# A change to a kernel

A Trainium2 kernel in raw Bass. Each change is traced through the code before it is run; then its result is given, and at the end why.

## The inputs

From the reference program:

~~~python
D_MODEL = 1024
BATCH = 1
SEQ = 512
DEPTH = 2
CHUNK = 64
Q_BLOCK = 128
HEAD_DIM = 64
A_HEADS = D_MODEL // HEAD_DIM
A_KV_HEADS = 4
IDX_HEADS = 8
IDX_DIM = 64
TOPK_MAX = 256
B_HEADS = D_MODEL // HEAD_DIM
D_FF = 4 * D_MODEL
ROPE_THETA = 10000.0
EPS = 1e-6
N_A = DEPTH // 2
N_B = DEPTH - N_A
A_Q = A_HEADS * HEAD_DIM
A_KV = A_KV_HEADS * HEAD_DIM
A_QI = IDX_HEADS * IDX_DIM
A_IN = A_Q + 2 * A_KV + A_QI + IDX_DIM + IDX_HEADS
A_SPLITS = [A_Q, A_Q + A_KV, A_Q + 2 * A_KV, A_Q + 2 * A_KV + A_QI, A_Q + 2 * A_KV + A_QI + IDX_DIM]
B_QK = B_HEADS * HEAD_DIM
B_KV_IN = 2 * B_QK + B_HEADS
N_MIXERS = 2
N_ATTN_LAYERS = (DEPTH + N_MIXERS - 1) // N_MIXERS
N_GMLP_LAYERS = DEPTH // N_MIXERS
N_HEADS = D_MODEL // HEAD_DIM
N_KV_HEADS = N_HEADS // 4
KV_GROUP = N_HEADS // N_KV_HEADS
Q_WIDTH = N_HEADS * HEAD_DIM
KV_WIDTH = N_KV_HEADS * HEAD_DIM
QKV_WIDTH = Q_WIDTH + 2 * KV_WIDTH
ROPE_PAIRS_AXIS = HEAD_DIM // 4
GRID_W = 64
GMLP_FFN = 6 * D_MODEL
N_MOD = 6
def setup_inputs(seed=0):
    out = dict(first_inputs(seed))
    for name, value in second_inputs(seed + 1).items():
        if name != "x":
            out[name + "_2"] = value
    return out
def setup_inputs(seed=0):
    import zlib
    import numpy as np
    out = dict(_drawn_inputs(seed))
    spreads = {}
    factors = {'g_attn_a': 3.299,
     'g_kv': 8.0,
     'g_attn_b': 8.0,
     'g_mlp': 4.682,
     'g_final': 5.289,
     'norm1_g_2': 2.997,
     'attn_q_norm_g_2': 8.0,
     'attn_k_norm_g_2': 8.0,
     'gmlp_b_in_2': 63.414,
     'gmlp_ln_g_2': 40.637,
     'gmlp_ln_b_2': 200.0,
     'gmlp_b_s_2': 43.427,
     'norm2_g_2': 8.0}
    for name, (base, spread) in spreads.items():
        noise = np.random.default_rng([zlib.crc32(name.encode()), seed]).standard_normal(out[name].shape)
        drawn = base * np.exp(spread * noise) if base else spread * noise
        out[name] = __import__('jax').numpy.asarray(drawn.astype(out[name].dtype))
    for name, factor in factors.items():
        out[name] = (out[name] * factor).astype(out[name].dtype)
    return out
~~~

## The kernel

This version passes the check below. Parts that the changes do not touch are left out, as marked.

~~~python
from contextlib import ExitStack
import numpy as np
import concourse.bass as bass
from concourse import mybir
ALU = mybir.AluOpType
ACT_F = mybir.ActivationFunctionType
F32 = mybir.dt.float32
F32R = mybir.dt.float32r
P = 128
S = 512
D = 1024
NT = S // P
KC = D // P
UC = 256
# ... lines 15 to 19 left out
MLP_ORDER = (("u", 0), ("u", 1), ("d", 0), ("u", 2), ("d", 1), ("u", 3), ("d", 2), ("d", 3))
class Gemm:
    def __init__(self, unit, tile, widths, by_token):
        self.unit, self.tile, self.widths, self.by_token = unit, tile, widths, by_token
# ... lines 24 to 28 left out
        self.end = tile + self.tiles
def gemm_table():
# ... lines 31 to 38 left out
    table, unit, tile, ends = {}, 0, 2 * NT, []
    for name, cols, by_token in order:
        g = table[name] = Gemm(unit, tile, [min(UC, cols - c) for c in range(0, cols, UC)], by_token)
# ... lines 42 to 44 left out
        unit += len(g.widths)
    return table, ends
GEMM, UNIT_END = gemm_table()
LAST_TILE = GEMM["m3d3"].end
# ... lines 49 to 54 stand in the diff
    shared = sum(x in SHARED for x in before)
    return KC * len(before), KC * len(before) - 3 * shared, 3 * shared
def low_parts(f, c):
    _, dve, pool = fill_base(f)
    if f not in SHARED:
        return dve + c + 1, pool
    return dve + c + 1 - (c + 2) // 3, pool + (c + 2) // 3
def square_base(e):
    n = EVENTS.index(e)
    extra = int(n > EVENTS.index("m1"))
# ... lines 65 to 71 left out
    def wait_ge(self, sem, value):
        if self.met.get(sem.name, 0) < value:
            self.met[sem.name] = value
            self.engine.wait_ge(sem, value)
# ... lines 76 to 78 left out
def body(nc, ctx, t, consts, out):
    def sem(name):
        return ctx.enter_context(nc.semaphore(name))
    def sb(name, shape, dt=F32, stack=ctx):
        return stack.enter_context(nc.sbuf_tensor(name, shape, dt))
    bank = [ctx.enter_context(nc.psum_tensor(f"bank{i}", [P, 512], F32)) for i in range(8)]
    def fill_up():
        at = -(-nc.sbuf_base // 32) * 32
# ... lines 87 to 91 left out
    HT = sb("HT", [P, KC, S])
    Xhi, Xlo = sb("Xhi", [P, KC, S], F32R), sb("Xlo", [P, KC, S], F32R)
    raw = [sb(f"raw{i}", [P, KC, UC]) for i in range(2)]
    whi = [sb(f"whi{i}", [P, KC, UC], F32R) for i in range(2)]
    wlo = [sb(f"wlo{i}", [P, KC, UC], F32R) for i in range(2)]
    tmp = [sb(f"tmp{i}", [P, S]) for i in range(4)]
    held = [sb(f"held{i}", [P, S]) for i in range(3)]
    rstd = sb("rstd", [P, S])
# ... lines 100 to 112 left out
    VEC, row, vec_rows = {}, 0, []
    for names, src in (
        (("g_attn_a",), t["g_attn_a"][0]), (("g_kv",), t["g_kv"]), (("g_attn_b",), t["g_attn_b"][0]),
        (("g_mlp0", "g_mlp1"), t["g_mlp"]), (("g_final",), t["g_final"]), (("n1_0", "n1_1"), t["norm1_g_2"]),
        (("n2_0", "n2_1"), t["norm2_g_2"]), (("c",), t["c_2"][0]), (("b_in",), t["gmlp_b_in_2"][0, 0:3072]),
    ):
# ... lines 119 to 124 left out
    for name, src in (("qg", t["attn_q_norm_g_2"]), ("kg", t["attn_k_norm_g_2"])):
        for half in range(2):
            vec_rows.append((R1[row:row + 1, 64 * half:64 * half + 64], src))
        VEC[name] = V1[:, row:row + 1]
# ... lines 129 to 148 left out
    Hhi, Hlo, ada, gained = [], [], [], None
    with ExitStack() as region:
        Hhi = [sb(f"Hhi{i}", [P, KC, S], F32R, region) for i in range(2)]
        Hlo = [sb(f"Hlo{i}", [P, KC, S], F32R, region) for i in range(2)]
        ada = [sb(f"ada{i}", [P, KC, UC], F32, region) for i in range(2)]
        gained = sb("gained", [P, S], F32, region)
    with ExitStack() as region:
        QB, KB, VB = sb("QB", [P, KC, S], F32, region), sb("KB", [P, KC, S], F32, region), sb("VB", [P, NT, D], F32, region)
# ... lines 157 to 180 left out
    ident_in, gain_in, vec_in, const_in, rope_in = (sem(n) for n in ("ident_in", "gain_in", "vec_in", "const_in", "rope_in"))
    x_in = [sem(f"x_in{i}") for i in range(NT)]
    raw_in = [sem(f"raw_in{i}") for i in range(2)]
    ada_in = [sem(f"ada_in{i}") for i in range(2)]
    tsum_in, rowa_in, bs_in, ln_in = (sem(n) for n in ("tsum_in", "rowa_in", "bs_in", "ln_in"))
    ws_in = [sem(f"ws_in{i}") for i in range(2)]
    out_done = sem("out_done")
    hi_done, lo_done, ada_step, ada_sum, mod_set, gain_set = (
        sem(n) for n in ("hi_done", "lo_done", "ada_step", "ada_sum", "mod_set", "gain_set"))
    tile_done, copied, h_set = sem("tile_done"), sem("copied"), sem("h_set")
    half_done = sem("half_done")
# ... lines 192 to 197 stand in the diff
    held_in, rot_full, rot_sin, rot_cos, rot_sum, rot_sump, key_copy, wi_full, wi_set = (
        sem(n) for n in ("held_in", "rot_full", "rot_sin", "rot_cos", "rot_sum", "rot_sump", "key_copy", "wi_full", "wi_set"))
    idx_full, idx_relu, idx_acc, idx_wt, idx_add, sel_step = (sem(n) for n in ("idx_full", "idx_relu", "idx_acc", "idx_wt", "idx_add", "sel_step"))
    sc_full, sc_out, ex_done, rc_done, pn_dve, pn_pool, tr_full, tr_act, tr_dve, pv_done = (
        sem(n) for n in ("sc_full", "sc_out", "ex_done", "rc_done", "pn_dve", "pn_pool", "tr_full", "tr_act", "tr_dve", "pv_done"))
    c_set, f_full, f_in, lf_act, lf_dve, cs_full, cq_set, ck_set, mh_set = (
        sem(n) for n in ("c_set", "f_full", "f_in", "lf_act", "lf_dve", "cs_full", "cq_set", "ck_set", "mh_set"))
    up_q, h_hi, up_r, h_lo = (sem(n) for n in ("up_q", "h_hi", "up_r", "h_lo"))
    hn_full, hn_root, hn_rec, hn_out, qn_sum, qn_root, qn_set = (
        sem(n) for n in ("hn_full", "hn_root", "hn_rec", "hn_out", "qn_sum", "qn_root", "qn_set"))
    z_root, z_recip, z_rows = (sem(n) for n in ("z_root", "z_recip", "z_rows"))
    gv_add, gv_act, gv_stat, gv_root, vn_act, vn_dve, ws_full, ws_set, ln_full, sum_full, side_set = (
        sem(n) for n in ("gv_add", "gv_act", "gv_stat", "gv_root", "vn_act", "vn_dve", "ws_full", "ws_set", "ln_full", "sum_full", "side_set"))
    gu_in, mix_full, mix_r, mix_q, y_hi, y_lo, o_act, o_dve, o_full = (
        sem(n) for n in ("gu_in", "mix_full", "mix_r", "mix_q", "y_hi", "y_lo", "o_act", "o_dve", "o_full"))
    ada_after = {GEMM[f"m{m}u0"].unit + 2 + i: 24 * m + i for m in range(2) for i in range(24)}
    def unit_source(u):
        name = max((g for g in GEMM if GEMM[g].unit <= u), key=lambda g: GEMM[g].unit)
        i = u - GEMM[name].unit
        k, at, r0 = GEMM[name].widths[i], UC * i, 0
        if name[0] == "m":
            m, g = int(name[1]), int(name[3])
            up, down = (t["w_up"], t["w_down"]) if m < 2 else (t["mlp_w_in_2"], t["mlp_w_out_2"])
            w = (up if name[2] == "u" else down)[m % 2]
            at, r0 = (at + g * D, 0) if name[2] == "u" else (at, g * D)
        elif name[:2] == "gu":
            w, at = t["gmlp_w_in_2"][0], at + int(name[2]) * D
# ... lines 225 to 234 left out
        if GEMM[name].by_token == 2:
            at, r0 = at - UC * (i % 2), r0 + D // 2 * (i % 2)
            return w[r0:r0 + D // 2, at:at + 2 * UC].rearrange("(c p) n -> p c n", p=P), k
        return w[r0:r0 + D, at:at + k].rearrange("(c p) n -> p c n", p=P), k
    def freed_table():
        table, n = [], {"copied": 4, "h_set": 4, "held_in": 0, "up_q": 0, "gv_add": 0, "gu_in": 0}
        sems = {"copied": copied, "h_set": h_set, "held_in": held_in, "up_q": up_q, "gv_add": gv_add, "gu_in": gu_in}
        table += [(h_set if c % 2 else copied, c // 2 + 1) for c in range(KC)]
        for name, gm in GEMM.items():
# ... lines 244 to 248 left out
            if name[0] == "g":
                by = "gv_add" if name == "gv" else "gu_in" if name[1] == "u" else "h_set"
            if name == "oc":
                n["h_set"] += KC
# ... lines 253 to 256 left out
    HALVES = [g.unit + i for g in GEMM.values() if g.by_token == 2 for i in range(0, len(g.widths), 2)]
    def by_rows(x):
        return x[:].rearrange("p (c h) n -> p c (h n)", h=2)
# ... lines 260 to 265 stand in the diff
        return S if a == "c" else (i + 1) * P
    def turned_by(a, r):
        return 48 * ATT[a] + r - r // 4, 16 * ATT[a] + r // 4 + 1
    def mix_parts(j):
        first, last = (P * j) // 192, (P * j + P - 1) // 192
        return [(0, P, first)] if first == last else [(0, 64, first), (64, 64, last)]
# ... lines 272 to 278 left out
    ROT_C = {15 + n: what for n, what in enumerate((("q", 0), ("q", 1), ("k", 0), ("q", 2), ("k", 1), ("q", 3), ("q", 4), ("q", 5), ("q", 6), ("q", 7)))}
    ROT_C_AT = {what: r for r, what in ROT_C.items()}
    def rotated(r):
        if r < 15:
            return held[r % 3]
# ... lines 284 to 289 stand in the diff
    def tensor_program(pe):
        pe_until = Until(pe)
        def wait_unit_half(u, half):
            pe_until.wait_ge(lo_done, 2 * u + half + 1)
        def wait_chunk(f, c):
            dve, pool = low_parts(f, c)
            pe_until.wait_ge(x_lo, dve)
            if pool and f in SHARED:
                pe_until.wait_ge(x_lop, pool)
        def wait_high(f, c):
            pe_until.wait_ge(x_hi, fill_base(f)[0] + c + 1)
# ... lines 301 to 331 stand in the diff
                    rows = min(P, gm.widths[i] - j)
                    g = gm.tile + o
                    b = bank[g % 4]
                    wait_bank(g)
                    for c in range(KC):
                        if j == 0 and c % 4 == 0:
                            wait_unit_half(u, c // 4)
                        if o == 0:
                            chunk(c)
                        pe.matmul(b[0:rows, :], whi[s][:, c, j:j + rows], hi[:, c, :], start=(c == 0), stop=False)
                        pe.matmul(b[0:rows, :], whi[s][:, c, j:j + rows], lo[:, c, :], start=False, stop=False)
                        m = pe.matmul(b[0:rows, :], wlo[s][:, c, j:j + rows], hi[:, c, :], start=False, stop=(c == KC - 1))
                    m.then_inc(tile_done, 1)
                    if after:
                        after(o)
                    o += 1
        def tm(name, chunk, after=None):
# ... lines 349 to 368 left out
        def tm_wide(name, chunk, after=None, first=None):
            gm = GEMM[name]
            if first:
                s = gm.unit % 2
                hi, lo = by_rows(whi[s]), by_rows(wlo[s])
# ... lines 374 to 386 left out
            for i in range(int(first is not None), len(gm.widths)):
                u, half = gm.unit + i, i % 2
                s = u % 2
                hi, lo = by_rows(whi[s]), by_rows(wlo[s])
                for q in range(NT):
# ... lines 392 to 395 left out
                    for k in range(KC // 2):
# ... lines 397 to 403 left out
                        m = pe.matmul(b[:], Xlo[:, c, q * P:(q + 1) * P], hi[:, k, :], start=False, stop=(c == KC - 1))
                    if half:
                        m.then_inc(tile_done, 1)
                        if after:
                            after(o)
                if not half:
                    m.then_inc(half_done, 1)
        X = (Xhi, Xlo)
        def to_rows(b, col, done, blocks=range(NT)):
# ... lines 413 to 421 stand in the diff
                    pe.matmul(bank[6 + i // 2][:, 2 * k + i % 2:2 * k + i % 2 + 1], total[:, i * P:(i + 1) * P], mean[:],
                              start=(k == 0 and i % 2 == 0), stop=False, skip_group_check=True)
            for h in range(2):
                if h:
                    pe_until.wait_ge(sq_done, done + KC * both)
                else:
                    pe_until.wait_ge(sq_half, half_base(e) + both)
                for k in range(both):
                    last = held[(both * (KC - 2) + k) % 3]
                    for i in (2 * h, 2 * h + 1):
# ... lines 432 to 439 stand in the diff
                pe_until.wait_ge(held_in, r + 1)
# ... lines 441 to 563 left out
        for i in range(4):
            wait_bank(GEMM["va"].end + i)
        attend("a",
               lambda h, i: QA[64 * (h % 2):64 * (h % 2) + 64, h // 2, i * P:(i + 1) * P],
# ... lines 568 to 574 stand in the diff
                if k:
                    pe_until.wait_ge(mod_set, k)
# ... lines 577 to 579 left out
            def after(stage, o):
                tile = 8 * stage + o
                if m < 2 and tile >= 4 and tile % 2 == 0 and tile // 2 - 2 < 24:
                    ada_sums(24 * m + tile // 2 - 2)
# ... lines 584 to 595 stand in the diff
                pe_until.wait_ge(*freed(GEMM["fb"].tile))
# ... lines 597 to 599 left out
            if o != 3:
# ... lines 601 to 607 stand in the diff
        tm_wide("vb", lambda c: wait_chunk("kv", c), after_vb)
        fm("qb", X, lambda c: wait_chunk("qb", c), first=lambda c: wait_high("qb", c))
        pe_until.wait_ge(cq_set, 2)
        pe_until.wait_ge(ck_set, 2)
        for i in range(4):
            wait_bank(GEMM["qb"].end + i)
        attend("b",
               lambda h, i: QB[64 * (h % 2):64 * (h % 2) + 64, h // 2, i * P:(i + 1) * P],
# ... lines 616 to 623 stand in the diff
            pe.matmul(bank[6 + n][:], head_mean[:], KS[n][:], start=True, stop=True).then_inc(hn_full, 1)
        def query_means(c):
# ... lines 626 to 628 left out
            for i in range(NT):
                m = pe.matmul(bank[6][:, 16 * i + 2 * c:16 * i + 2 * c + 2], tmp[c % 2][:, i * P:(i + 1) * P], head_mean[:, 0:P:64], start=True, stop=True)
# ... lines 631 to 645 left out
        fm("qc", X, lambda c: wait_chunk("c", c), after_qc)
# ... lines 647 to 653 left out
        for i in range(4):
            wait_bank(GEMM["vc"].end + i)
        attend("c",
               lambda h, i: QC[64 * (h % 2):64 * (h % 2) + 64, h // 2, i * P:(i + 1) * P],
# ... lines 658 to 665 stand in the diff
                k = (o - 5) // 4
# ... lines 667 to 669 left out
                for g in range(4):
                    m = pe.transpose(bank[4 + k % 2][:, g * P:(g + 1) * P], tmp[k % 2][:, g * P:(g + 1) * P], ident[:])
                m.then_inc(ws_full, 1)
            if o == 18:
                pe_until.wait_ge(ln_in, 32)
                pe_until.wait_ge(ws_set, 3)
                pe.transpose(bank[4][:, 0:48], tmp[2][0:48, 0:P], ident[0:48, 0:48]).then_inc(ln_full, 1)
# ... lines 677 to 693 left out
        for g in range(3):
# ... lines 695 to 697 left out
            def after_go(o, g=g):
                for j in MIX_AFTER[f"go{g}"].get(o, ()):
                    mix(j)
# ... lines 701 to 706 stand in the diff
            for half in range(2):
# ... lines 708 to 715 left out
                for c in range(4):
                    g = GEMM["m3d3"].tile + 4 * half + c
                    pe_until.wait_ge(*freed(g))
                    m = pe.transpose(b[:, c * P:(c + 1) * P], HT[:, 4 * half + c, i * P:(i + 1) * P], ident[:])
                m.then_inc(o_full, 1)
    def scalar_program(act):
        act_until = Until(act)
        def split(u):
            src, k = raw[u % 2], unit_width(u)
            for half in range(2):
                c0, c1 = 4 * half, 4 * half + 4
                if half == 0:
                    act_until.wait_ge(raw_in[u % 2], 16 * (u // 2 + 1))
                    if u - 2 in HALVES:
                        act_until.wait_ge(half_done, HALVES.index(u - 2) + 1)
                    elif u >= 2:
                        act_until.wait_ge(tile_done, UNIT_END[u - 2])
                act.activation(whi[u % 2][:, c0:c1, 0:k], src[:, c0:c1, 0:k], ACT_F.Copy).then_inc(hi_done, 1)
        def units(name, evacuate, ahead=0):
            gm, o = GEMM[name], 0
            for i, n in enumerate(gm.tiles_of):
                if ahead <= i < len(UNIT_END) - gm.unit - 1:
                    split(gm.unit + i + 1)
                for _ in range(n):
                    evacuate(o)
                    o += 1
        def wait_tile(g):
            act_until.wait_ge(tile_done, g + 1)
# ... lines 744 to 752 left out
        def square(e, g, c, gain=None):
            done, added = square_base(e)
            both = 1 if gain is None else 2
            if c == KC - 2:
                act.activation(warm[:], eps[:, 0:1], ACT_F.Sqrt)
            for h in range(1 + (c == KC - 1)):
                at = slice(256 * h, 256 * h + 256) if c == KC - 1 else slice(0, S)
                if c == KC - 1 and h == 0:
                    act_until.wait_ge(half_set, EVENTS.index(e) + 1)
                else:
                    act_until.wait_ge(*freed(g))
                for k, total in enumerate((rstd, gained)[:both]):
                    n = both * (c - 1) + k
                    q = total if c == 0 else held[n % 3]
                    if n >= 3:
                        act_until.wait_ge(sq_add, added + n - 2)
                    a = act.activation(q[:, at], HT[:, c, at], ACT_F.Square, scale=1.0 if k == 0 else gain[:, c:c + 1])
                    a.then_inc(sq_half if c == KC - 1 and h == 0 else sq_done, 1)
        def root(e, gain=False):
            n = EVENTS.index(e)
            for h in range(2):
                act_until.wait_ge(ms_full, 2 * n + h + 1)
# ... lines 775 to 780 stand in the diff
                wait_tile(g)
# ... lines 782 to 787 left out
                act.activation(held[r % 3][0:rows, :], bank[g % 4][0:rows, :], ACT_F.Copy).then_inc(held_in, 1)
# ... lines 789 to 793 left out
        def attend(a):
            base = 64 * ATT[a]
            for n in range(len(STEPS) + SUM + 1):
# ... lines 797 to 802 left out
                if TURN <= n < len(STEPS) + TURN:
                    w = width(a, STEPS[n - TURN][1])
                    for e in range(2):
                        r = 2 * (n - TURN) + e
                        if r % 4:
# ... lines 808 to 810 left out
                            act.activation(TURNED[a][r % 6][:, 0:w], bank[4 + e][:, 0:w], ACT_F.Copy).then_inc(tr_act, 1)
                if n > SUM and (n - SUM) % NT == 0:
                    c = (n - SUM) // NT - 1
                    act_until.wait_ge(pv_done, 32 * ATT[a] + n - SUM)
                    act.activation(Xhi[:, c, :], bank[6 + c % 2][:], ACT_F.Copy).then_inc(x_hi, 1)
        def mlp(m, last=None):
            for stage, (f, g) in enumerate(MLP_ORDER):
# ... lines 818 to 828 stand in the diff
                    act.activation(Hhi[g % 2][:, o, :], tmp[v % 2][:], ACT_F.Square).then_inc(h_hi, 1)
                def down(o, gm=gm, g=g):
                    if g == 3 and m < 3:
# ... lines 832 to 838 stand in the diff
                act_until.wait_ge(xsq_done, i)
# ... lines 840 to 842 left out
        act.activation(rcol[:, 0:NT], rcol[:, 0:NT], ACT_F.Sqrt, bias=eps[:, 0:1], scale=1.0 / D).then_inc(ms_root, 1)
        split(0)
        for c in range(0, KC, 2):
            wait_tile(c)
            act.activation(HT[:, c, :], bank[c % 4][:], ACT_F.Copy).then_inc(copied, 1)
# ... lines 848 to 880 left out
        def evac_va(o):
# ... lines 882 to 886 left out
            wait_tile(g)
# ... lines 888 to 908 stand in the diff
        units("fb", evac_fb)
        def evac_vb(o):
            g = GEMM["vb"].tile + o
            if o == 1:
# ... lines 913 to 915 left out
                act.activation(LF[:, 3, :], LF[:, 2, :], ACT_F.Exp, scale=-1.0).then_inc(lf_act, 1)
# ... lines 917 to 919 left out
            if o == 4:
                act_until.wait_ge(cs_full, 1)
                act_until.wait_ge(c_set, 6)
                for r in (32, 96):
                    act.activation(CQ[r:r + 16, :], bank[6][0:16, :], ACT_F.Copy, scale=8.0).then_inc(cq_set, 1)
            wait_tile(g)
            act.activation(VB[:, o % 4, S * (o // 4):S * (o // 4) + S], bank[g % 4][:], ACT_F.Copy).then_inc(copied, 1)
        units("vb", evac_vb)
# ... lines 928 to 936 stand in the diff
        def evac_kc(n):
            g = GEMM["kc"].tile + n
            wait_tile(g)
            act.activation(KH[n][:], bank[g % 4][:], ACT_F.Copy)
# ... lines 941 to 967 left out
        units("oc", lambda o: square("oc", GEMM["oc"].tile + o, o))
# ... lines 969 to 973 left out
        def evac_gv(o):
            i, at = o % 4, S * (o // 4)
# ... lines 976 to 1001 left out
            units(f"go{g}", lambda o, g=g: square("go", GEMM["go2"].tile + o, o) if g == 2 else None)
# ... lines 1003 to 1008 left out
    def vector_program(dve):
        dve_until = Until(dve)
        h_at = [0] * KC
# ... lines 1012 to 1015 left out
        def wait_tile(g):
            dve_until.wait_ge(tile_done, g + 1)
        def fill(f, gain, shift, rows, from_start=False):
            _, lo0, _ = fill_base(f)
            q0 = KC * NORMED.index(f)
            def low(c):
                q, hi, lo = tmp[c % 4][:], Xhi[:, c, :].bitcast(F32), Xlo[:, c, :]
# ... lines 1023 to 1043 left out
        def add_to_h(g, o, gate=None, halves=False):
            wait_tile(g)
            dve_until.wait_ge(h_set, h_at[o])
            b = bank[g % 4]
            for h in range(1 + halves):
                at = slice(256 * h, 256 * h + 256) if halves else slice(0, S)
                if gate is None:
                    d = dve.tensor_tensor(HT[:, o, at], b[:, at], HT[:, o, at], ALU.add)
                else:
# ... lines 1053 to 1058 stand in the diff
                for k, total in enumerate((rstd, gained)[:both]):
                    n = both * (c - 1) + k
                    dve_until.wait_ge(sq_done, done + both * c + k + 1)
                    if c > 1:
                        dve_until.wait_ge(sq_add, added + n + 1 - both)
                    dve.tensor_tensor(total[:], total[:], held[n % 3][:], ALU.add).then_inc(sq_add, 1)
        def recip(e):
            n = EVENTS.index(e)
            for h in range(2):
                dve_until.wait_ge(ms_root, 2 * n + h + 2)
                dve.reciprocal(rcol[:, NT + 2 * h:NT + 2 * h + 2], rcol[:, 2 * h:2 * h + 2]).then_inc(ms_recip, 1)
# ... lines 1070 to 1091 left out
        def attend(a, mask):
            base, hi0 = 64 * ATT[a], fill_base(a + "o")[0]
            for n in range(len(STEPS) + SUM + 1):
                if n < len(STEPS):
                    i = STEPS[n][1]
                    w = width(a, i)
                    for r in (2 * n, 2 * n + 1):
# ... lines 1099 to 1104 left out
                        if mk is None:
                            at = 16 * i + 2 * STEPS[n][0] + r % 2
# ... lines 1107 to 1129 left out
        def ada_block(k):
            src, a, cd = ada[k % 2], acc[k % 2], cond[:, 2, :]
# ... lines 1132 to 1144 left out
        def mod_gains():
# ... lines 1146 to 1151 left out
            dve.tensor_tensor(FG[:], GM[:, 0, :], VEC["g_final"], ALU.mult).then_inc(gain_set, 1)
        def mlp(m, gate=None):
            for stage, (f, g) in enumerate(MLP_ORDER):
                gm = GEMM[f"m{m}{f}{g}"]
                if m == 1 and stage == 7:
                    mod_gains()
                for o in range(KC):
                    tile = 8 * stage + o
                    if m < 2 and o % 2 == 0 and 2 <= tile < 50:
                        ada_block(24 * m + tile // 2 - 1)
                    if m < 2 and o % 2 == 0 and 4 <= tile < 52:
# ... lines 1163 to 1168 stand in the diff
                            dve_until.wait_ge(h_lo, v - 1)
                        dve.tensor_tensor(r[:], tmp[v % 2][:], tmp[v % 2][:], ALU.mult).then_inc(up_r, 1)
                        dve_until.wait_ge(h_hi, v + 1)
                        dve_until.wait_ge(up_r, v + 1)
                        dve.tensor_tensor(Hlo[g % 2][:, o, :], r[:], Hhi[g % 2][:, o, :].bitcast(F32), ALU.subtract).then_inc(h_lo, 1)
                    else:
# ... lines 1175 to 1180 stand in the diff
        dve.memset(ones[:], 1.0).then_inc(set_done, 1)
        dve_until.wait_ge(ms_root, 1)
        dve.reciprocal(rcol[:, NT:2 * NT], rcol[:, 0:NT]).then_inc(ms_recip, 1)
        for c in range(1, KC, 2):
            wait_tile(c)
            dve.tensor_copy(HT[:, c, :], bank[c % 4][:]).then_inc(h_set, 1)
            h_written(c)
        dve_until.wait_ge(vec_full, 1)
        dve.tensor_copy(V1[:, 0:KC], bank[4][:, 0:KC]).then_inc(vec_set, 1)
        dve_until.wait_ge(vec_set, 1)
        dve_until.wait_ge(rows_full, 1)
# ... lines 1192 to 1259 left out
        dve_until.wait_ge(vec_set, 2)
        dve.tensor_tensor(cond[:, 2, :], cond[:, 1, :], VEC["c"], ALU.mult).then_inc(silu_step, 1)
# ... lines 1262 to 1269 left out
        attend("a", mask_a)
# ... lines 1271 to 1284 stand in the diff
                          bf[:].unsqueeze(1).to_broadcast([P, NT, 16]), ALU.add).then_inc(f_in, 1)
        dve_until.wait_ge(f_in, 1)
# ... lines 1287 to 1291 left out
        dve.tensor_tensor(LF[:, 0, :], LF[:, 1, :], LF[:, 3, :], ALU.subtract).then_inc(lf_dve, 1)
        dve_until.wait_ge(cs_full, 1)
        dve_until.wait_ge(cq_set, 2)
# ... lines 1295 to 1308 stand in the diff
        recip("m1")
        dve_until.wait_ge(z_root, 2)
        dve.reciprocal(zcol[:, NT:2 * NT], zcol[:, 0:NT]).then_inc(z_recip, 1)
        wait_rows("m1")
        dve_until.wait_ge(gain_set, 5)
        fill("c", FG, mod(0, 0), bank[4])
        def key_norm(n):
# ... lines 1316 to 1318 left out
            dve.scalar_tensor_tensor(KH[n][:], KH[n][:], VEC["kg"], KS[n][:], ALU.mult, ALU.mult).then_inc(hn_out, 1)
# ... lines 1320 to 1346 left out
            add_to_h(GEMM["oc"].tile + o, o, mod(0, 2), halves=(o == KC - 1))
# ... lines 1348 to 1356 left out
        for o in range(GEMM["gv"].tiles):
            i, at, g = o % 4, S * (o // 4), GEMM["gv"].tile + o
# ... lines 1359 to 1422 left out
        wait_rows("go")
# ... lines 1424 to 1428 left out
    def gpsimd_program(pool):
        pool_until = Until(pool)
        def split(u):
            src, k = raw[u % 2], unit_width(u)
            for half in range(2):
# ... lines 1434 to 1443 stand in the diff
                        each(o)
                    o += 1
        def fill(f):
            hi0 = fill_base(f)[0]
            for c in (1, 4, 7):
                pool_until.wait_ge(x_hi, hi0 + c + 1)
                pool.tensor_tensor(Xlo[:, c, :], tmp[c % 4][:], Xhi[:, c, :].bitcast(F32), ALU.subtract).then_inc(x_lop, 1)
        def rotation(r, rope, rows=P):
            pool_until.wait_ge(rot_full, r + 1)
            pool_until.wait_ge(rope_in, 16 if r < 15 else 32)
            pool.tensor_tensor(rotated(r)[0:rows, :], rotated(r)[0:rows, :], rope[0:rows, 0, :], ALU.mult).then_inc(rot_cos, 1)
# ... lines 1455 to 1458 left out
        def attend(a, ahead=None):
# ... lines 1460 to 1484 left out
        units("ka", lambda o: rotation(12 + o, rope_a))
# ... lines 1486 to 1496 stand in the diff
        pool_until.wait_ge(c_set, 1)
# ... lines 1498 to 1503 left out
        pool.memset(CQ[0:16, :], 1.0).then_inc(c_set, 1)
# ... lines 1505 to 1511 stand in the diff
        units("qb")
        pool_until.wait_ge(ck_set, 2)
        pool_until.wait_ge(const_in, 64)
        def head_rows(c):
            if c >= 2:
                pool_until.wait_ge(sc_full, 64 + 8 * (c - 1))
            pool.tensor_scalar(MH[c % 2][:], CK[:], one_hot[:, c:c + 1], None, ALU.mult).then_inc(mh_set, 1)
        head_rows(0)
# ... lines 1520 to 1525 stand in the diff
            if o in (3, 4):
# ... lines 1527 to 1533 left out
        units("oc")
# ... lines 1535 to 1540 left out
    def sync_program(sp):
        sp_until = Until(sp)
        def load(u):
            if u >= 2:
                sp_until.wait_ge(lo_done, 2 * u - 2)
            src, k = unit_source(u)
            g = max((g for g in GEMM.values() if g.unit <= u), key=lambda g: g.unit)
            dst = by_rows(raw[u % 2]) if g.by_token == 2 else raw[u % 2][:, :, 0:k]
# ... lines 1549 to 1552 left out
                sp_until.wait_ge(tile_done, GEMM["ob" if layer else "oa"].tile + 1)
# ... lines 1554 to 1562 left out
        for dst, src in vec_rows[1:]:
            sp.dma_start(dst, src).then_inc(vec_in, 16)
        for dst, name in ((head_mean, "head_mean"), (perm[0], "perm_half"), (perm[1], "perm_pair"), (one_hot, "one_hot")):
# ... lines 1566 to 1571 left out
                sp_until.wait_ge(tile_done, GEMM["oa"].tile + 1)
# ... lines 1573 to 1653 left out
~~~

## The check

Each version is built for the chip and then run in the instruction-level simulator with its race detector on. The run must end, and the outputs must be finite and agree with the reference within bounds. A version can fail by a data race, a semaphore race, a deadlock, NaN or inf, wrong values, a read of memory that it has not written, or a refusal by the build. The simulator fills memory that was never written with NaN and refuses most reads of bytes that still belong to an earlier tile.

## Change 1, to the kernel above

~~~diff
--- before.py
+++ after.py
@@ -49,6 +49,7 @@
 NORMED = ("a", "m0", "kv", "qb", "m1", "c", "m2", "g", "m3")
 FILLS = ("a", "ao", "m0", "kv", "qb", "bo", "m1", "c", "co", "m2", "g", "m3")
 SHARED = ("a", "m0", "kv", "qb", "m1")
+PLAIN = ("m0", "kv", "m1")
 EVENTS = ("oa", "m0", "ob", "m1", "oc", "m2", "go")
 def fill_base(f):
     before = FILLS[:FILLS.index(f)]
@@ -192,6 +193,7 @@
     xq_done, x_hi, x_lo, x_lop = (sem(n) for n in ("xq_done", "x_hi", "x_lo", "x_lop"))
     half_set, sq_half, sq_done, sq_add, ms_full, ms_root, ms_recip, rows_full, rows_kept = (
         sem(n) for n in ("half_set", "sq_half", "sq_done", "sq_add", "ms_full", "ms_root", "ms_recip", "rows_full", "rows_kept"))
+    plain_hi, plain_lo, scaled = (sem(n) for n in ("plain_hi", "plain_lo", "scaled"))
     gs_dve, gs_act = (sem(n) for n in ("gs_dve", "gs_act"))
     set_done, xsq_done, vec_full, vec_set, silu_exp, silu_step = (
         sem(n) for n in ("set_done", "xsq_done", "vec_full", "vec_set", "silu_exp", "silu_step"))
@@ -260,6 +262,7 @@
     def unit_width(u):
         return next(g.widths[u - g.unit] for g in GEMM.values() if g.unit <= u < g.unit + len(g.widths))
     STEPS = [(c, i) for c in range(KC) for i in range(NT)]
+    PLAIN_AT = {"m0": (Hhi[1], Hlo[1]), "kv": (Hhi[0], Hlo[0]), "m1": (Hhi[1], Hlo[1])}
     ATT = {"a": 0, "b": 1, "c": 2}
     PROBS, TURNED = {"a": PA, "b": PBB, "c": PC}, {"a": TA, "b": TB, "c": TC}
     def width(a, i):
@@ -284,6 +287,7 @@
         kind, n = ROT_C[r]
         return KH[n] if kind == "k" else held[n % 3]
     FREED = freed_table()
+    EVENT_OF = {"m0": "oa", "kv": "m0", "m1": "ob"}
     VB_TURN = 0
     def freed(g):
         return FREED[g]
@@ -301,31 +305,40 @@
         def wait_bank(g):
             if g >= 4:
                 pe_until.wait_ge(*freed(g - 4))
-        def fm(name, source, chunk, after=None, first=None):
-            hi, lo = source
+        def fm(name, source, chunk, after=None, first=None, plain=None):
             gm, o = GEMM[name], 0
-            if first:
-                s = gm.unit % 2
+            leads = [(source, first, chunk)] if first else []
+            if plain:
+                at = KC * PLAIN.index(plain)
+                leads.insert(0, (PLAIN_AT[plain], lambda c: pe_until.wait_ge(plain_hi, at + c + 1), lambda c: pe_until.wait_ge(plain_lo, at + c + 1)))
+            for i, ((hi, lo), high, whole) in enumerate(leads):
+                u, g = gm.unit + i, gm.tile + o
+                s = u % 2
                 for j in range(2):
-                    wait_bank(gm.tile + j)
+                    wait_bank(g + j)
                 for c in range(KC):
                     if c % 4 == 0:
-                        wait_unit_half(gm.unit, c // 4)
-                    first(c)
+                        wait_unit_half(u, c // 4)
+                    if plain and i == 0 and c == 2:
+                        mean_squares(EVENT_OF[plain])
+                    if plain and i == 0 and c == 4:
+                        norm_rows(EVENT_OF[plain])
+                    high(c)
                     for j in range(2):
-                        b = bank[(gm.tile + j) % 4]
+                        b = bank[(g + j) % 4]
                         pe.matmul(b[:], whi[s][:, c, j * P:(j + 1) * P], hi[:, c, :], start=(c == 0), stop=False)
                         pe.matmul(b[:], wlo[s][:, c, j * P:(j + 1) * P], hi[:, c, :], start=False, stop=False)
-                    chunk(c)
+                    whole(c)
                     for j in range(2):
-                        m = pe.matmul(bank[(gm.tile + j) % 4][:], whi[s][:, c, j * P:(j + 1) * P], lo[:, c, :], start=False, stop=(c == KC - 1))
+                        m = pe.matmul(bank[(g + j) % 4][:], whi[s][:, c, j * P:(j + 1) * P], lo[:, c, :], start=False, stop=(c == KC - 1))
                         if c == KC - 1:
                             m.then_inc(tile_done, 1)
-                o = 2
+                o += 2
                 if after:
-                    after(0)
-                    after(1)
-            for i in range(int(first is not None), len(gm.widths)):
+                    after(o - 2)
+                    after(o - 1)
+            hi, lo = source
+            for i in range(len(leads), len(gm.widths)):
                 u = gm.unit + i
                 s = u % 2
                 for j in range(0, gm.widths[i], P):
@@ -413,9 +426,9 @@
             for i in blocks:
                 m = pe.matmul(b[:, i * P:(i + 1) * P], col[:, i:i + 1].to_broadcast([P, P]), ident[:], start=True, stop=True)
             m.then_inc(done, 1)
-        def norm_rows(e, gain=False):
+        def mean_squares(e, gain=False):
             done, added = square_base(e)
-            n, both = EVENTS.index(e), 1 + gain
+            both = 1 + gain
             pe_until.wait_ge(sq_add, added + (KC - 2) * both)
             for k, total in enumerate((rstd, gained)[:both]):
                 for i in range(NT):
@@ -432,8 +445,9 @@
                         m = pe.matmul(bank[6 + h][:, 2 * k + i % 2:2 * k + i % 2 + 1], last[:, i * P:(i + 1) * P], mean[:],
                                       start=False, stop=(k == both - 1 and i % 2 == 1), skip_group_check=True)
                 m.then_inc(ms_full, 1)
+        def norm_rows(e, gain=False):
             for h in range(2):
-                pe_until.wait_ge(ms_recip, 2 * n + h + 2)
+                pe_until.wait_ge(ms_recip, 2 * EVENTS.index(e) + h + 2)
                 to_rows(bank[4 if gain else 6], rcol[:, NT:2 * NT], rows_full, (2 * h, 2 * h + 1))
         def rotation(r, p, rows=P):
             if r < 15:
@@ -568,7 +582,6 @@
                lambda h, w: KA[h // 4][64 * (h % 2):64 * (h % 2) + 64, 0:w],
                lambda h, j: VA[:, j, 64 * (h // 4):64 * (h // 4) + 64])
         fm("oa", X, lambda c: wait_chunk("ao", c))
-        norm_rows("oa")
         def mlp(m):
             def ada_sums(k):
                 pe_until.wait_ge(ada_step, 8 * (k + 1))
@@ -584,12 +597,12 @@
             for stage, (f, g) in enumerate(MLP_ORDER):
                 name, done = f"m{m}{f}{g}", lambda o, stage=stage: after(stage, o)
                 if f == "u":
-                    fm(name, X, lambda c: wait_chunk(f"m{m}", c), done, first=(lambda c: wait_high(f"m{m}", c)) if g == 0 else None)
+                    fm(name, X, lambda c: wait_chunk(f"m{m}", c), done, first=(lambda c: wait_high(f"m{m}", c)) if g == 0 else None,
+                       plain=f"m{m}" if g == 0 and m < 2 else None)
                 else:
                     fm(name, (Hhi[g % 2], Hlo[g % 2]), lambda c, g=g: pe_until.wait_ge(h_lo, 32 * m + 8 * g + c + 1), done)
         mlp(0)
-        norm_rows("m0")
-        fm("kb", X, lambda c: wait_chunk("kv", c), first=lambda c: wait_high("kv", c))
+        fm("kb", X, lambda c: wait_chunk("kv", c), first=lambda c: wait_high("kv", c), plain="kv")
         fm("fb", X, lambda c: wait_chunk("kv", c))
         def after_vb(o):
             if o == VB_TURN:
@@ -601,7 +614,7 @@
                 return
             pe_until.wait_ge(lf_dve, 3)
             pe_until.wait_ge(tsum_in, 32)
-            pe_until.wait_ge(rows_kept, 1)
+            pe_until.wait_ge(rows_kept, PLAIN.index("kv") + 1)
             for i in range(NT):
                 m = pe.matmul(bank[6][0:16, P * i:S], LF[:, 0, 16 * i:16 * i + 16], tsum[:, 0:S - P * i], start=(i == 0), stop=(i == NT - 1))
             m.then_inc(cs_full, 1)
@@ -616,8 +629,8 @@
                lambda h, w: KB[64 * (h % 2):64 * (h % 2) + 64, h // 2, 0:w],
                lambda h, j: VB[:, j, 64 * h:64 * h + 64])
         fm("ob", X, lambda c: wait_chunk("bo", c))
-        norm_rows("ob")
         mlp(1)
+        mean_squares("m1", True)
         norm_rows("m1", True)
         def key_means(n):
             pe_until.wait_ge(held_in, 16 + n)
@@ -658,8 +671,10 @@
                lambda h, w: KCC[h // 4][64 * (h % 2):64 * (h % 2) + 64, 0:w],
                lambda h, j: VC[:, j, 64 * (h // 4):64 * (h // 4) + 64])
         fm("oc", X, lambda c: wait_chunk("co", c))
+        mean_squares("oc")
         norm_rows("oc")
         mlp(2)
+        mean_squares("m2")
         norm_rows("m2")
         def after_gv(o):
             if o in (5, 9, 13, 17):
@@ -701,6 +716,7 @@
             fm(f"gu{g}", X, lambda c: wait_chunk("g", c), after_gu)
             fm(f"go{g}", (Yhi, Ylo), lambda c, g=g: pe_until.wait_ge(y_lo, 8 * g + c + 1), after_go,
                first=lambda c, g=g: pe_until.wait_ge(y_hi, 8 * g + c + 1))
+        mean_squares("go")
         norm_rows("go")
         mlp(3)
         for i in range(NT):
@@ -775,6 +791,20 @@
                 act.activation(rcol[:, 2 * h:2 * h + 2], bank[6 + h][:, 2 * gain:2 * gain + 2], ACT_F.Sqrt, bias=eps[:, gain:gain + 1]).then_inc(ms_root, 1)
             for h in range(2 * gain):
                 act.activation(zcol[:, 2 * h:2 * h + 2], bank[6 + h][:, 0:2], ACT_F.Sqrt, bias=eps[:, 0:1]).then_inc(z_root, 1)
+        def plain(f, gain, g, c):
+            act_until.wait_ge(*freed(g))
+            if f == "kv" and c == 0:
+                act_until.wait_ge(tile_done, GEMM["m0d2"].end)
+            act.activation(PLAIN_AT[f][0][:, c, :], HT[:, c, :], ACT_F.Copy, scale=gain[:, c:c + 1]).then_inc(plain_hi, 1)
+        def keep_rows(f):
+            act_until.wait_ge(rows_full, 2 * EVENTS.index(EVENT_OF[f]) + 3)
+            act.activation(rstd[:], bank[6][:], ACT_F.Copy).then_inc(rows_kept, 1)
+        def unscaled(f, g, o):
+            if f in PLAIN and o < 2:
+                act_until.wait_ge(scaled, 2 * PLAIN.index(f) + o + 1)
+                return held[o]
+            wait_tile(g)
+            return bank[g % 4]
         def hold(name, r0, rows=P):
             def evacuate(o):
                 g, r = GEMM[name].tile + o, r0 + o
@@ -818,11 +848,11 @@
                 gm = GEMM[f"m{m}{f}{g}"]
                 def up(o, gm=gm, g=g):
                     v = 32 * m + 8 * g + o
-                    wait_tile(gm.tile + o)
+                    src = unscaled(f"m{m}" if g == 0 else None, gm.tile + o, o)
                     if v >= 2:
                         act_until.wait_ge(up_r, v - 1)
                         act_until.wait_ge(h_hi, v - 1)
-                    act.activation(tmp[v % 2][:], bank[(gm.tile + o) % 4][:], ACT_F.Relu).then_inc(up_q, 1)
+                    act.activation(tmp[v % 2][:], src[:], ACT_F.Relu).then_inc(up_q, 1)
                     act_until.wait_ge(up_q, v + 1)
                     if g >= 2 and o == 0:
                         act_until.wait_ge(tile_done, GEMM[f"m{m}d{g - 2}"].end)
@@ -832,7 +862,9 @@
                         if m == 1 and o == 0:
                             act_until.wait_ge(gs_act, 1)
                         square(f"m{m}", gm.tile + o, o, GS if m == 1 else None)
-                units(f"m{m}{f}{g}", up if f == "u" else down)
+                        if m == 0:
+                            plain("kv", VEC["g_kv"], gm.tile + o, o)
+                units(f"m{m}{f}{g}", up if f == "u" else down, ahead=int(m < 2 and stage == 0))
         for i in range(NT):
             act_until.wait_ge(x_in[i], 16)
             if i:
@@ -888,21 +920,26 @@
             act.activation(VA[:, o, :], bank[g % 4][:, 0:256], ACT_F.Copy).then_inc(copied, 1)
         units("va", evac_va)
         attend("a")
-        units("oa", lambda o: square("oa", GEMM["oa"].tile + o, o))
+        def evac_oa(o):
+            square("oa", GEMM["oa"].tile + o, o)
+            plain("m0", VEC["g_mlp0"], GEMM["oa"].tile + o, o)
+        act_until.wait_ge(vec_set, 3)
+        units("oa", evac_oa)
         root("oa")
+        split(GEMM["m0u0"].unit + 1)
         fill("m0", None, GEMM["oa"].end)
+        keep_rows("m0")
         mlp(0)
         root("m0")
+        split(GEMM["kb"].unit + 1)
         fill("kv", None, GEMM["m0u3"].end)
-        act_until.wait_ge(rows_full, 2 * EVENTS.index("m0") + 3)
-        act.activation(rstd[:], bank[6][:], ACT_F.Copy).then_inc(rows_kept, 1)
+        keep_rows("kv")
         def keep_heads(name, dst):
             def evacuate(o):
-                g = GEMM[name].tile + o
-                wait_tile(g)
-                act.activation(dst[:, o, :], bank[g % 4][:], ACT_F.Copy).then_inc(copied, 1)
+                src = unscaled("kv" if name == "kb" else None, GEMM[name].tile + o, o)
+                act.activation(dst[:, o, :], src[:], ACT_F.Copy).then_inc(copied, 1)
             return evacuate
-        units("kb", keep_heads("kb", KB))
+        units("kb", keep_heads("kb", KB), ahead=1)
         def evac_fb(o):
             wait_tile(GEMM["fb"].tile)
             act.activation(FT[:], bank[GEMM["fb"].tile % 4][0:16, :], ACT_F.Copy).then_inc(copied, 1)
@@ -928,9 +965,14 @@
         fill("qb", None, GEMM["vb"].end)
         units("qb", keep_heads("qb", QB))
         attend("b")
-        units("ob", lambda o: square("ob", GEMM["ob"].tile + o, o))
+        def evac_ob(o):
+            square("ob", GEMM["ob"].tile + o, o)
+            plain("m1", VEC["g_mlp1"], GEMM["ob"].tile + o, o)
+        units("ob", evac_ob)
         root("ob")
+        split(GEMM["m1u0"].unit + 1)
         fill("m1", None, GEMM["ob"].end)
+        keep_rows("m1")
         mlp(1)
         root("m1", True)
         fill("c", mod(0, 0), GEMM["m1u3"].end)
@@ -1053,6 +1095,16 @@
                     d = dve.scalar_tensor_tensor(HT[:, o, at], b[:, at], gate[:, o:o + 1], HT[:, o, at], ALU.mult, ALU.add)
                 d.then_inc(half_set if halves and h == 0 else h_set, 1)
             h_written(o)
+        def plain(f, gain, c):
+            hi, lo = PLAIN_AT[f]
+            dve_until.wait_ge(plain_hi, KC * PLAIN.index(f) + c + 1)
+            dve_until.wait_ge(h_set, h_at[c])
+            dve.scalar_tensor_tensor(lo[:, c, :], HT[:, c, :], gain[:, c:c + 1], hi[:, c, :].bitcast(F32), ALU.mult, ALU.subtract).then_inc(plain_lo, 1)
+        def scale_tile(f, g, o):
+            dve_until.wait_ge(rows_kept, PLAIN.index(f) + 1)
+            dve_until.wait_ge(x_lop, low_parts(f, KC - 1)[1])
+            wait_tile(g)
+            dve.tensor_tensor(held[o][:], bank[g % 4][:], rstd[:], ALU.mult).then_inc(scaled, 1)
         def add_square(e, c, both=1):
             done, added = square_base(e)
             if 0 < c < KC - 1:
@@ -1163,6 +1215,8 @@
                         ada_out(24 * m + tile // 2 - 2)
                     if f == "u":
                         v = 32 * m + 8 * g + o
+                        if m < 2 and g == 0 and o < 2:
+                            scale_tile(f"m{m}", gm.tile + o, o)
                         r = tmp[2 + v % 2]
                         dve_until.wait_ge(up_q, v + 1)
                         if v >= 2:
@@ -1175,6 +1229,8 @@
                         add_to_h(gm.tile + o, o, gate, halves=(m < 3 and g == 3 and o == KC - 1))
                         if g == 3 and m < 3:
                             add_square(f"m{m}", o, 2 if m == 1 else 1)
+                            if m == 0 and o < KC - 1:
+                                plain("kv", VEC["g_kv"], o)
         dve.memset(eps[:, 0:1], EPS).then_inc(set_done, 1)
         dve.memset(eps[:, 1:2], EPS * EPS).then_inc(set_done, 1)
         dve.memset(mean[:], 1.0 / D).then_inc(set_done, 1)
@@ -1271,14 +1327,21 @@
         for o in range(KC):
             add_to_h(GEMM["oa"].tile + o, o, halves=(o == KC - 1))
             add_square("oa", o)
+            if o == 0:
+                dve_until.wait_ge(vec_set, 3)
+            if o < KC - 1:
+                plain("m0", VEC["g_mlp0"], o)
         recip("oa")
+        plain("m0", VEC["g_mlp0"], KC - 1)
         wait_rows("oa")
-        dve_until.wait_ge(vec_set, 3)
         fill("m0", VEC["g_mlp0"], None, bank[6])
         mlp(0)
         recip("m0")
+        plain("kv", VEC["g_kv"], KC - 1)
         wait_rows("m0")
         fill("kv", VEC["g_kv"], None, bank[6])
+        for o in range(2):
+            scale_tile("kv", GEMM["kb"].tile + o, o)
         dve_until.wait_ge(f_full, 1)
         dve_until.wait_ge(vec_in, 16 * (len(vec_rows) - 1))
         dve.tensor_tensor(LF[:, 0, :].rearrange("p (i h) -> p i h", h=16), bank[5][:, 0:NT * 16].rearrange("p (i h) -> p i h", h=16),
@@ -1295,14 +1358,17 @@
         dve_until.wait_ge(c_set, 6)
         for o in (0, 64):
             dve.tensor_scalar(CK[o:o + 16, :], bank[6][0:16, :], -8.0, None, ALU.mult).then_inc(ck_set, 1)
-        dve_until.wait_ge(rows_kept, 1)
+        dve_until.wait_ge(rows_kept, PLAIN.index("kv") + 1)
         fill("qb", VEC["g_attn_b"], None, rstd)
         dve_until.wait_ge(tsum_in, 32)
         attend("b", lambda i, w: tri[:, 384 - i * P:384 - i * P + w])
         for o in range(KC):
             add_to_h(GEMM["ob"].tile + o, o, halves=(o == KC - 1))
             add_square("ob", o)
+            if o < KC - 1:
+                plain("m1", VEC["g_mlp1"], o)
         recip("ob")
+        plain("m1", VEC["g_mlp1"], KC - 1)
         wait_rows("ob")
         fill("m1", VEC["g_mlp1"], None, bank[6])
         mlp(1)
@@ -1434,10 +1500,10 @@
                 c0, c1 = 4 * half, 4 * half + 4
                 pool_until.wait_ge(hi_done, 2 * u + half + 1)
                 pool.tensor_tensor(wlo[u % 2][:, c0:c1, 0:k], src[:, c0:c1, 0:k], whi[u % 2][:, c0:c1, 0:k].bitcast(F32), ALU.subtract).then_inc(lo_done, 1)
-        def units(name, each=None):
+        def units(name, each=None, ahead=0):
             gm, o = GEMM[name], 0
             for i, n in enumerate(gm.tiles_of):
-                if gm.unit + i + 1 < len(UNIT_END):
+                if ahead <= i < len(UNIT_END) - gm.unit - 1:
                     split(gm.unit + i + 1)
                 for _ in range(n):
                     if each:
@@ -1486,11 +1552,13 @@
         units("va", lambda o: rotation(14, rope_a) if o == 0 else None)
         attend("a")
         units("oa")
+        split(GEMM["m0u0"].unit + 1)
         fill("m0")
         def mlp(m):
-            for f, g in MLP_ORDER:
-                units(f"m{m}{f}{g}")
+            for stage, (f, g) in enumerate(MLP_ORDER):
+                units(f"m{m}{f}{g}", ahead=int(m < 2 and stage == 0))
         mlp(0)
+        split(GEMM["kb"].unit + 1)
         fill("kv")
         pool_until.wait_ge(tile_done, GEMM["m0d3"].end)
         pool.memset(CK[:], 0.0).then_inc(c_set, 1)
@@ -1505,7 +1573,7 @@
         pool_until.wait_ge(c_set, 5)
         pool.memset(CQ[64:80, :], 1.0).then_inc(c_set, 1)
         pool_until.wait_ge(c_set, 6)
-        units("kb")
+        units("kb", ahead=1)
         units("fb")
         units("vb")
         fill("qb")
@@ -1520,6 +1588,7 @@
         head_rows(1)
         attend("b", head_rows)
         units("ob")
+        split(GEMM["m1u0"].unit + 1)
         fill("m1")
         mlp(1)
         def rotations_c(o):
~~~

### Trace

1. The diff, hunk by hunk.
 - `PLAIN`, `PLAIN_AT`, `EVENT_OF` and three semaphores, `plain_hi`, `plain_lo`, `scaled`, are added. No buffer is added.
 - PE `fm` gets `leads`. With `plain`, unit 0 (tiles 0, 1) multiplies `PLAIN_AT` operands in `Hhi`/`Hlo`, and unit 1 (tiles 2, 3) multiplies X.
 - `norm_rows` is split into `mean_squares` and `norm_rows`, called at c==2 and c==4 of the plain lead for m0, kv, m1, and one after the other elsewhere.
 - ACT gains `plain`, `keep_rows` (bank 6 to `rstd`) and `unscaled` (read `held[o]`). `split(unit+1)` moves ahead of the fills, with `ahead=1`.
 - DVE gains `plain` and `scale_tile` (bank times `rstd` into `held[o]`). The `rows_kept` threshold moves to 2.
 - Pool mirrors the moved splits.

2. Loop arithmetic in `fm`. For m0u0, `leads` has two entries. i=0 takes `gm.unit`, tiles 0, 1; `o += 2`; i=1 takes `gm.unit+1`, tiles 2, 3; the tail starts at `range(2, 4)` with o=4. `tile_done` rises once per tile, in tile order. For qb, go and m2 there is one lead and the tail starts at 1, as before. With no lead, o stays 0 and `if o == 0: chunk(c)` still runs. The callbacks get 0,1 then 2,3. Indices agree.

3. Weights. Does the second lead find unit+1 split in time, and is no unit split twice? `units("oa")` splits m0u0's unit 0 at its last trip. Then comes `split(GEMM["m0u0"].unit + 1)`, and `ahead=1` skips i=0, so i=1 splits unit+2. Pool has the same sequence. ACT's split waits `UNIT_END[u - 2]`, the last oa unit, which owes nothing to m0. `load(u)` waits `lo_done` of unit u-2 only. No cycle.

4. Is there a wait cycle around the early mean? PE c=0,1 needs `plain_hi` 2 and `plain_lo` 2. DVE trip o=0 does add_to_h, add_square, `plain(0)`; ACT does `square(0)`, then `plain(0)`; neither needs PE beyond oa tiles. At c=2 PE waits `sq_add` and the last squares, which ACT issues in trip 7, before `plain(7)`. Then `ms_full` feeds `root("oa")`, `ms_root` feeds `recip`, and DVE issues `plain(..., KC - 1)` after `recip` but before `wait_rows`. PE c=2,3 needs `plain_lo` 4 only; at c=4 `norm_rows` needs `ms_recip`, already underway; c=7 needs `plain_lo` 8. The fill follows `rows_full`. No edge points back. kv and m1 have the same form, with offsets 8 and 16.

5. Vector gains. `vec_set` 3 is waited by ACT before `units("oa")` and by DVE at o==0. Its increment is in omitted lines. No printed ACT line from attend on and no printed DVE line between attend and the old wait raises it, so the earlier wait adds no visible cycle.

6. Buffers of `plain`. m0 and m1 use index 1 during oa/ob. oa's tile 0 reads every chunk of X, so every attention product is finished before the first `h_set` lets ACT write. `m0u1` refills `Hhi[1]` only after its own tiles, issued behind m0u0 on PE, whose matmuls complete in order by the Trainium skill's TensorE page. For kv, index 0 was last read by m0d2; `if f == "kv" and c == 0` waits `GEMM["m0d2"].end`, and DVE is behind `plain_hi`.

7. Does KB overwrite the kv operand while tile 1 still runs? `QB, KB, VB` open the second region in the order in which `Hhi[0]`, `Hhi[1]`, `Hlo[0]` open the first, each 8*512*4 = 16 KiB. So KB lies on `Hhi[1]`, QB on `Hhi[0]`, VB on `Hlo[0]`. kb's first unit reads `Hhi[0]` and `Hlo[0]`; KB misses both. `Hhi[1]`'s last reader, m0d3, precedes kb tile 0 on PE. QB and VB are written after later GEMMs.

8. `rstd` and bank 6. `keep_rows("m0")` waits 2*0+3 = 3: one initial row event plus two halves; kv waits 5, m1 waits 7. `rows_full` comes after PE's mean matmuls, so `rstd` and `held[0]` are done with as operands. Could ACT's read of bank 6 collide with DVE's fill from bank 6? ACT runs it after its own `fill`, whose high parts follow DVE's products; the fill body is partly omitted, but kv already had this order. Could PE rewrite bank 6 too soon? PE next writes bank 6 in the following event's `mean_squares`, behind tile 4, whose `wait_bank` needs `up_q` of tile 0, behind `scaled`, behind `rows_kept`. After kb, `after_vb` waits `rows_kept` 2.

9. `held`. `scale_tile` writes held[0] and held[1]. PE's last operand is `held[6 % 3]` = held[0], ordered by `rows_full` and `rows_kept`; held[1] was read last by DVE itself, with add_square's waits. ACT reads after `scaled` 1, 2 (m0), 3, 4 (kv), 5, 6 (m1). The next writers of held are ACT squares, behind ACT's own wait on `up_q` after those reads (m0, m1) or behind ACT's waits for later tiles whose `wait_bank` needs `copied` (kv).

10. `tmp`. ACT formerly waited for the tile, hence for PE's use of X. Tiles 0, 1 no longer depend on X, so could `tmp[0]` be overwritten under Pool's fill, which reads tmp[1], tmp[0], tmp[3]? `dve_until.wait_ge(x_lop, low_parts(f, KC - 1)[1])` is 6 for m0, all three Pool parts. DVE's own low parts stand before `scale_tile` on its strict FIFO, and ACT's fill reads precede `keep_rows`. DVE's `tmp[2 + v % 2]` writes come after the same waits.

11. PSUM release. Tile 0's bank is read by DVE, while `freed` names `up_q` or `copied`; ACT raises those only after `scaled`, so the release covers the DVE read. Tile 1 uses another bank.

12. Arithmetic and operands. Each token's factor commutes with the contraction, so (H*gain)W times `rstd` is the normalised product. Bank 6 holds [P, 512] rows by token, matching the tile's free axis. `lo` subtracts `hi` bitcast to F32, as the other low parts do. DVE's `scale_tile` has one PSUM input. ACT Copy takes a per-partition scale, which the ScalarE page gives for an ACTIVATE. DVE's re-read of HT waits `h_set` at `h_at[c]`.

13. Weighing. No fault was followed to a failure. The riskiest access is ACT's early write of `tmp[0]` for tile 0, while the fill may still be in progress; the `x_lop` wait in `scale_tile` closes it. Remaining doubt is in omitted fill and attention lines. The forecast is that the version passes.

Verdict before the run: it passes the check (chance of passing: 85 in 100).

### Result

The version passed the check. It also gave the right result on a Trainium2 chip.

## Why change 1 passed

A near version failed with a data race:

~~~text
RaceCondition: Single-core race (core 0)
WRITE(tmp0) without proper synchronization with prior op READ(tmp0) which is Pool instruction #109, but this WRITE is only synchronized with Pool instructions through #108.
Prior Instruction I-21906 :  PL TensorTensor wait:S[x_hi]>=21 out=[dt.float32r@Xlo_set+2048:[[4096, 128], [1, 512]]] in=[dt.float32@tmp0_set:[[512, 128], [1, 512]], dt.float32@Xhi_set+2048:[[4096, 128], [1, 512]]] op=AluOpType.subtract  update:S[x_lop]++1
Current Instruction I-14398 : ACT Activation wait:S[scaled]>=1 out=[dt.float32@tmp0_set:[[512, 128], [1, 512]]] in=[dt.float32@held0_set:[[512, 128], [1, 512]], 0, 1, 0] func=ActivationFunctionType.Relu  update:S[up_q]++1
~~~

From that version to this one:

~~~diff
--- before.py
+++ after.py
@@ -1103,4 +1103,5 @@
         def scale_tile(f, g, o):
             dve_until.wait_ge(rows_kept, PLAIN.index(f) + 1)
+            dve_until.wait_ge(x_lop, low_parts(f, KC - 1)[1])
             wait_tile(g)
             dve.tensor_tensor(held[o][:], bank[g % 4][:], rstd[:], ALU.mult).then_inc(scaled, 1)
~~~

The easiest break is `tmp[0]` at the first tile of m0u0. Pool's `fill` reads `tmp[c % 4]` for c = 1, 4, 7, so tmp[1], tmp[0] and tmp[3]. ACT's `up` writes `tmp[v % 2]` with Relu.

Formerly `up` waited for tile 0. That tile multiplied X, so PE had already waited for every Pool low part. Now tiles 0 and 1 multiply `PLAIN_AT`, and ACT waits only `scaled`. Neither `rows_kept` nor the tile itself waits for Pool's read of tmp[0]; the tile waits only for Pool's weight split, through `lo_done`.

The near version's message names this pair. The prior read is Pool's subtract of tmp0 into `Xlo_set+2048`, which is chunk 4 (4*512), after `x_hi` 21 = 16 + 4 + 1, so it is m0's fill. The current write is the Relu into tmp0 from held0, waiting `scaled` 1. It was synchronized with Pool only through #108, and the read is #109.

The one line that differs is `dve_until.wait_ge(x_lop, low_parts(f, KC - 1)[1])`. For m0 it waits 3 + 3 = 6, after all three Pool parts, before DVE raises `scaled`. For kv and m1 it waits 9 and 15.

The rule that a write must be ordered after another engine's earlier read comes from the message; the missing path comes from the code.

The trace in hindsight. The forecast was right. Step 10 decided it: it asked about `tmp[0]` under Pool's fill and closed it with the `x_lop` wait of 6, exactly the line the near version lacked. 

Left-out lines carry part of steps 3 (order of the units, rest of `load`), 5 (who raises `vec_set`), 7 (region bases) and 8 and 10 (the ACT and DVE fill bodies). The simulator pass settles that these hid no race or deadlock in its run. The correct result on the chip was stated separately. kv and m1 without the wait: not run past the first message.

To carry over. When a consumer stops waiting for a matmul tile and waits on a new semaphore instead, list what that tile's operands had ordered, such as another engine's reads of a scratch buffer, and find the line that now orders each.
